# A change to a kernel

A Trainium2 kernel in raw Bass. Each change is traced through the code before it is run; then its result is given, and at the end why.

## The inputs

From the reference program:

~~~python
D_MODEL = 1024
BATCH = 1
SEQ = 512
DEPTH = 2
N_META = 16
ROPE_THETA = 500000.0
EPS = 1e-6
Q_BLOCK = 128
CHUNK = 128
NEG = -1e30
MLA_HEADS = 8
MLA_NOPE = 64
MLA_ROPE = 32
MLA_QK = MLA_NOPE + MLA_ROPE
MLA_V = 64
MLA_Q_RANK = 384
MLA_KV_RANK = 256
SSD_HEADS = 8
SSD_HEAD_DIM = 64
SSD_INNER = SSD_HEADS * SSD_HEAD_DIM
SSD_GROUPS = 2
SSD_STATE = 64
SSD_CONV = 5
SSD_CONV_CH = SSD_INNER + 2 * SSD_GROUPS * SSD_STATE
DIFF_HEADS = 4
DIFF_QK = 64
DIFF_V = 2 * DIFF_QK
DIFF_ROPE = DIFF_QK // 4
MLSTM_HEADS = 4
MLSTM_QK = 64
MLSTM_V = 128
D_MIX = MLA_HEADS * MLA_V + SSD_INNER + DIFF_HEADS * DIFF_V + MLSTM_HEADS * MLSTM_V
D_FF = -(-8 * D_MODEL // (3 * 256)) * 256
IN_COLS = sum(IN_SPLITS)
kernel_name = 'hybrid_mla_ssd_diff_mlstm_encoder'
~~~

The reference program's inputs, by name, type and shape:

~~~text
x: float32 [1, 512, 1024]
meta_tokens: float32 [16, 1024]
attn_norm_g: float32 [2, 1024]
w_in: float32 [2, 1024, 5056]
mla_q_norm_g: float32 [2, 384]
mla_kv_norm_g: float32 [2, 256]
mla_w_uq: float32 [2, 384, 768]
mla_w_ukv: float32 [2, 256, 1024]
mla_q_head_g: float32 [2, 96]
mla_k_head_g: float32 [2, 96]
mla_out_g: float32 [2, 512]
ssd_conv_w: float32 [2, 5, 768]
ssd_conv_b: float32 [2, 768]
ssd_dt_bias: float32 [2, 2, 8]
ssd_a_log: float32 [2, 2, 8]
ssd_d: float32 [2, 8]
ssd_norm_g: float32 [2, 512]
diff_q_head_g: float32 [2, 64]
diff_k_head_g: float32 [2, 64]
diff_lambda: float32 [2, 4, 64]
diff_out_g: float32 [2, 128]
mlstm_i_bias: float32 [2, 2, 4]
mlstm_f_bias: float32 [2, 2, 4]
mlstm_out_g: float32 [2, 128]
w_out: float32 [2, 2048, 1024]
ffn_norm_g: float32 [2, 1024]
w_ffn_in: float32 [2, 1024, 5632]
w_ffn_out: float32 [2, 2816, 1024]
~~~

## The kernel

This version passes the check below. Parts that the changes do not touch are left out, as marked.

~~~python
from contextlib import ExitStack
import numpy as np
import concourse.bass as bass
from concourse import mybir
FP32 = mybir.dt.float32
FP32R = mybir.dt.float32r
ALU = mybir.AluOpType
ACT = mybir.ActivationFunctionType
AX = mybir.AxisListType
DEPTH, D_MODEL, N_META, SEQ = 2, 1024, 16, 512
EPS, NEG = 1e-6, -1e30
P = 128
T = N_META + SEQ
HALF = T // 2
KD = D_MODEL // P
TILES = [(i * P, min(P, T - i * P)) for i in range(-(-T // P))]
NT = len(TILES)
# ... lines 18 to 23 stand in the diff
ML_H, ML_QK, ML_V = 4, 64, 128
D_FF = 2816
KF = D_FF // P
KM = 16
XS, BM, CM, MISC, ZT, MO, DQ, DK, MQ, MK, MV, CQ, CKV, DV = 0, 4, 5, 6, 7, 11, 15, 19, 23, 25, 27, 31, 34, 36
N_IN = 40
G_SSD, G_ML = 15, 31
SLOT = KD * P
S_OUT1, S_OUT2 = N_IN, N_IN + KD
# ... lines 33 to 35 left out
RAW = 2
PARTS = 2
N_RAW = N_SLOT + 1
UQ_HEADS = 3
G_OUT1, G_OUT2, G_FIN, G_FOUT = N_IN, N_IN + KD, N_IN + 2 * KD, N_IN + 2 * KD + 2 * KF
N_GROUP = G_FOUT + KD
# ... lines 42 to 45 left out
NDEC = 2 * SSD_H + 2 * ML_H
C_ML, C_DT, C_NM = 2 * SSD_H, NDEC, NDEC + 2 * SSD_H
NCOL = C_NM + 2 * ML_H
def layout(fields):
    at, out = 0, {}
    for name, n in fields:
# ... lines 52 to 58 stand in the diff
                         ("conv_w", 6 * TAPS), ("conv_b", 6), ("ssd_g", 4), ("ssd_d", SSD_H), ("dq_g", 1), ("dk_g", 1),
                         ("diff_out_g", 1), ("ml_out_g", 1), ("bias", 1), ("a_log", 1), ("i_bias", 1), ("lam", 4 * DIFF_QK),
                         ("lambda_init", 2)])
STEPS_SSD, STEPS_ML, STEPS = 2 * SSD_H * NT, 2 * ML_H * NT, 2 * (SSD_H + ML_H) * NT
N_ATT_M = MLA_H * NT
N_ATT = N_ATT_M + 2 * DIFF_H * NT
SQ_D, SQ_S, SQ_C, SQ_M = 0, 8, 12, 17
N_SQ = SQ_M + 2 * MLA_H
RS_A, RS_D, RS_S, RS_C, RS_M, RS_F = 0, 1, 9, 10, 12, 12 + 2 * MLA_H
N_RS = RS_F + 1
JOB_UNITS = {4: (SQ_C, 3, RS_C), 6: (SQ_C + 3, 2, RS_C + 1)}
# ... lines 70 to 72 left out
        self.sem, self.per = sem, per
    def at(self, layer, k):
        return layer * self.per + k
def trunk(nc, x_t, w_stream, w_heads, params, consts, out):
    ctx = ExitStack()
    with ctx:
        def sb(name, shape, dtype=FP32):
# ... lines 80 to 82 left out
        def signal(name, per):
            return Signal(ctx.enter_context(nc.semaphore(name)), per)
        h = sb("h", [P, KD, T])
        proj_at = nc.sbuf_base
        proj = sb("proj", [P, N_IN * T])
        proj_r = overlaid("proj_r", [P, N_IN * T], FP32R, proj_at)
        mix = sb("mix", [P, KM * T], FP32R)
        raw = sb("raw", [P, RAW, SLOT])
        parts_at = nc.sbuf_base
        parts = sb("parts", [P, PARTS, 2, SLOT], FP32R)
        w_head = overlaid("w_head", [P, 4, SLOT], FP32, parts_at)
# ... lines 94 to 98 left out
        rstd = sb("rstd", [P, T])
# ... lines 100 to 102 left out
        qh = sb("qh", [P, 2, WIDE])
        kh = sb("kh", [P, 2, T])
# ... lines 105 to 108 left out
        con = sb("con", [P, N_CONST])
# ... lines 110 to 124 left out
        pb = ctx.enter_context(nc.psum_tensor("pb", [P, 8, 512], FP32))
        def C(name, rows_=slice(0, P)):
            return con[rows_, CONST[name][0]:CONST[name][1]]
# ... lines 128 to 130 left out
        def tile_of(buf, k, a=0, b=T, rows_=slice(0, P)):
            return buf[rows_, k * T + a:k * T + b]
        def halves(ap):
            return ap.rearrange("p (a b) -> p a b", b=HALF)
        def pair(p, rows_=slice(0, P)):
            return pb[rows_, 2 * p:2 * p + 2, 0:HALF]
# ... lines 137 to 155 left out
        def mixed_parts(k):
            return tile_of(mix, k), tile_of(proj_r, MIXED[k])
        def act_parts(k):
            lead = tile_of(proj_r, k if k < DQ else k + KM)
# ... lines 160 to 163 left out
        def mask(d, j):
# ... lines 165 to 171 left out
            v = u - 2 * SSD_H
            return v // 2, v % 2, 2 * SSD_H + (v % 2) * ML_H + v // 2
# ... lines 174 to 201 stand in the diff
        def bank_pair(g):
            if G_SSD <= g < G_ML:
# ... lines 204 to 211 left out
        const_in = signal("const_in", 0)
        table_in = signal("table_in", 0)
# ... lines 214 to 216 left out
        cleared = signal("cleared", 0)
        loaded = [signal(f"loaded{s}", 0) for s in range(RAW)]
        head_in = [signal(f"head_in{s}", 1) for s in range(4)]
# ... lines 220 to 222 left out
        mixed = signal("mixed", KM)
        w_used = signal("w_used", N_SLOT)
        evac = signal("evac", N_GROUP)
# ... lines 226 to 231 left out
        rs_ready = signal("rs_ready", N_RS)
        rs_used = signal("rs_used", 8 + 1 + 2 + 2 * MLA_H)
# ... lines 234 to 240 left out
        rows_ready = signal("rows_ready", 1)
        rows_split = signal("rows_split", 2)
# ... lines 243 to 250 stand in the diff
        tr_evac = signal("tr_evac", 7 * NT)
        cb_ps = signal("cb_ps", 2 * NT)
# ... lines 253 to 267 left out
        p_ps = signal("p_ps", 2 * MLA_H)
# ... lines 269 to 283 left out
        dve_chain = signal("dve_chain", 0)
# ... lines 285 to 287 left out
        def _(sp):
            for k in range(KD):
# ... lines 290 to 305 stand in the diff
                    for c in range(4):
                        sp.dma_start(w_head[:, c, :], w_heads[4 * l + c, :, :]).then_inc(head_in[c].sem, 16)
            for k in range(KD):
                sp.wait_ge(evac.sem, evac.at(DEPTH - 1, G_FOUT + k + 1))
                sp.dma_start(out[:, k, :], h[:, k, N_META:T]).then_inc(stored.sem, 16)
            sp.wait_ge(stored.sem, 16 * KD)
        @block.gpsimd
        def _(pool):
            nc.gpsimd.memset(v_tok[:, :], 0.0).then_inc(cleared.sem, 1)
            nc.gpsimd.memset(mbuf[:, :, :], 0.0).then_inc(cleared.sem, 1)
# ... lines 316 to 322 stand in the diff
                pool.wait_ge(lead_ready.sem, n + 1)
                nc.gpsimd.tensor_tensor(parts[:, n % PARTS, 1, :], w, parts[:, n % PARTS, 0, :].bitcast(FP32),
                                        ALU.subtract).then_inc(split.sem, 1)
            def mixed_split(l, k):
                lead, other = mixed_parts(k)
                nc.gpsimd.tensor_copy(lead, tile_of(proj, MIXED[k])).then_inc(mixed_lead.sem, 1)
                pool.wait_ge(mixed_lead.sem, mixed_lead.at(l, k + 1))
                nc.gpsimd.tensor_tensor(other, tile_of(proj, MIXED[k]), lead.bitcast(FP32), ALU.subtract).then_inc(mixed.sem, 1)
            for l in range(DEPTH):
                for s in range(N_SLOT):
                    rest(l, s)
# ... lines 334 to 345 stand in the diff
                    if MO + 1 <= s < MO + 5:
                        f = s - MO - 1
                        pool.wait_ge(o_tanh.sem, o_tanh.at(l, f + 1))
                        nc.gpsimd.tensor_scalar(tile_of(proj, MO + f), tile_of(proj, MO + f), 0.5, 0.5,
                                                ALU.mult, ALU.add).then_inc(o_sig.sem, 1)
                    if s == N_IN - 1:
                        pool.wait_ge(w_used.sem, w_used.at(l, N_IN))
                        pool.wait_ge(rs_used.sem, rs_used.at(l, 9))
# ... lines 354 to 360 left out
                        nc.gpsimd.tensor_tensor(tile_of(proj, DQ + t), tile_of(proj, DQ + t), C("cos_d"),
                                                ALU.mult).then_inc(qcos.sem, 1)
        @block.tensor
        def _(pe):
            def product(p, lhs_t, rhs, start, stop, rows_=slice(0, P)):
                for a in range(2):
                    last = nc.tensor.matmul(pb[rows_, 2 * p + a, 0:HALF], lhs_t, rhs[:, a * HALF:(a + 1) * HALF],
                                            start=start, stop=stop)
                return last
# ... lines 370 to 375 left out
                product(0, C("ones"), rstd2, True, True).then_inc(res_sum.sem, 1)
# ... lines 377 to 396 left out
            def beside(l, g, j, operand, chunks):
                if chunks[j][0] == 0 and chunks[j][1] > 0:
                    pe.wait_ge(evac.sem, evac.at(l, g))
                split_product(l, g, *chunks[j], operand)
# ... lines 401 to 410 left out
            def out_transposes(l, idx, src, i):
                b = 4 + idx % 2
                pe.wait_ge(tr_evac.sem, tr_evac.at(l, max(idx - 1, 0)))
                for f in range(4):
                    last = src(b, f, i)
                last.then_inc(tr_ready.sem, 1)
# ... lines 417 to 419 left out
                    return nc.tensor.transpose(pb[0:w, b, f * P:(f + 1) * P], tile_of(proj, tile0 + f, a, a + w), C("ident"))
                return one
            def to_features(buf):
                def one(b, f, i):
                    w = TILES[i][1]
# ... lines 425 to 432 stand in the diff
                        for k in range(KD):
# ... lines 434 to 444 stand in the diff
                    nc.tensor.matmul(o, kh[0:NDEC, 1, a:a + w], C("lin_i", slice(0, NDEC)), start=False, stop=False)
                    last = nc.tensor.matmul(o, mbuf[0:NDEC, 1, a:a + w], C("lin_sp", slice(0, NDEC)), start=False, stop=True)
                last.then_inc(cols_ps.sem, 1)
# ... lines 448 to 460 left out
                for u in range(2 * SSD_H):
                    hd, d, _ = unit(u)
                    if d == 0:
                        pe.wait_ge(y_evac.sem, y_evac.at(l, max(hd - 1, 0)))
                    for j, (_, kw) in enumerate(TILES):
# ... lines 466 to 469 left out
                        for i in blocks:
                            last = nc.tensor.matmul(pb[:, 6 + hd % 2, i * SSD_P:(i + 1) * SSD_P],
# ... lines 472 to 482 left out
                            product(1, C("perm_d"), tile_of(proj, DQ + u - 4), True, True).then_inc(rot_ready.sem, 1)
# ... lines 484 to 511 left out
                for n in range(STEPS_ML):
# ... lines 513 to 521 left out
                    for i in (range(j, NT) if d == 0 else range(j + 1)):
                        first = (j == 0 and i in (0, 3)) if d == 0 else (i, j) in ((0, 0), (3, 3))
                        c = (i % 3) * (ML_V + 1)
                        last = nc.tensor.matmul(pb[:, 4 + i // 3, c:c + ML_V + 1],
# ... lines 526 to 539 left out
                pe.wait_ge(loaded[n_uv % RAW].sem, 16 * (n_uv // RAW + 1))
                w_uv = raw[:, n_uv % RAW, :]
                pe.wait_ge(nd_evac.sem, nd_evac.at(l, 2 * ML_H))
                pe.wait_ge(rs_used.sem, rs_used.at(l, 11))
                def v_product(i):
                    a, wd = TILES[i]
                    pe.wait_ge(v_ready.sem, v_ready.at(l, max(i - 1, 0)))
                    for c in range(2):
                        last = nc.tensor.matmul(pb[0:wd, 4 + i % 2, 0:512], tile_of(proj, CKV + c, a, a + wd),
# ... lines 549 to 579 stand in the diff
                    if n < N_ATT_M and i == 0:
                        pe.wait_ge(roped.sem, roped.at(l, 8 + 2 * hd + 2))
                    product(n % 2, q, k, True, True).then_inc(s_ps.sem, 1)
                def turn(n):
# ... lines 584 to 587 left out
                    nc.tensor.transpose(pb[0:w, TAIL_O, 0:P], ebuf[:, n % 2, a:a + w], C("ident")).then_inc(tail_ps.sem, 1)
                    pe.wait_ge(pt_main.sem, pt_main.at(l, n))
                    for j, (a, w) in enumerate(TILES[:-1]):
                        last = nc.tensor.transpose(pb[:, TURN, j * P:(j + 1) * P], ebuf[:, n % 2, a:a + w], C("ident"))
                    last.then_inc(t_ps.sem, 1)
                def values(n):
                    _, _, v, dv, _, _, _ = att(n)
# ... lines 595 to 597 left out
                    for j, (_, w) in enumerate(TILES):
                        last = nc.tensor.matmul(pb[:, TAIL_O, P:P + dv], mbuf[0:w, n % 2, j * P:(j + 1) * P],
# ... lines 600 to 605 left out
                def first_prep(stage, hd):
                    pe.wait_ge(evac.sem, evac.at(l, N_IN))
# ... lines 608 to 611 left out
                for n in range(N_ATT_M):
                    hd, i = n // NT, n % NT
                    if n + 1 < N_ATT_M:
# ... lines 615 to 630 stand in the diff
                pe.wait_ge(tr_evac.sem, tr_evac.at(l, TR_OA + NT))
                scores(N_ATT_M)
                for n in range(N_ATT_M, N_ATT):
# ... lines 634 to 641 stand in the diff
                beside(l, G_OUT2 - 1, 0, mixed_parts, ((0, KD),))
                pe.wait_ge(o_evac.sem, o_evac.at(l, N_ATT))
# ... lines 644 to 647 left out
                pe.wait_ge(p_ready.sem, p_ready.at(l, N_ATT))
                pe.wait_ge(evac.sem, evac.at(l, G_OUT2))
# ... lines 650 to 670 left out
        def _(act):
            chained = [0]
            def link(ins):
                chained[0] += 1
                ins.then_inc(act_chain.sem, 1)
                act.wait_ge(act_chain.sem, chained[0])
# ... lines 677 to 717 left out
            def lead(l, s):
                l, s = l + s // N_SLOT, s % N_SLOT
                if l == DEPTH:
                    return
                n, r = l * N_SLOT + s, l * N_RAW + s + (s >= N_IN)
                act.wait_ge(loaded[r % RAW].sem, 16 * (r // RAW + 1))
                if n >= PARTS:
                    act.wait_ge(w_used.sem, n - PARTS + 1)
                if s == N_IN:
                    act.wait_ge(p_ps.sem, p_ps.at(l, 2 * MLA_H))
                nc.scalar.activation(parts[:, n % PARTS, 0, :], raw[:, r % RAW, :], ACT.Copy).then_inc(lead_ready.sem, 1)
            act.wait_ge(par_in.sem, 16)
            act.wait_ge(eps_ready.sem, 1)
            for l in range(DEPTH):
                if l == 0:
                    nc.scalar.preload_act_table_set("natural_log_exp_and_others")
# ... lines 734 to 741 stand in the diff
                    if g < G_SSD:
                        lead(l, g + 1)
                    if 0 <= g - 2 < 6:
                        f = g - 2
                        act.wait_ge(conv_ready.sem, conv_ready.at(l, f + 1))
                        nc.scalar.activation(tile_of(proj, f), kh[:, f % 2, :], ACT.Silu).then_inc(conv_act.sem, 1)
# ... lines 748 to 788 left out
                for n in range(STEPS_SSD, STEPS):
# ... lines 790 to 797 left out
                    if (v, j) == (4, 2):
                        act.wait_ge(rs_used.sem, rs_used.at(l, 9))
                        rsqrt(l, SQ_C + 3, 3, Q_RANK, rstd2)
                    if (v, j) == (6, 2):
                        act.wait_ge(rs_used.sem, rs_used.at(l, 10))
                        rsqrt(l, SQ_C + 5, 3, KV_RANK, rstd2)
                    if j == 1:
                        lead(l, G_ML + v + 1)
# ... lines 806 to 825 stand in the diff
                    if n + 1 < N_ATT_M:
# ... lines 827 to 846 stand in the diff
                out_squares(l, 2 * NT, o_dif)
                out_rstd(l, 2, DIFF_H)
                lead(l, S_OUT2 + 1)
                for k in range(KD):
                    lead(l, S_OUT2 + k + 2)
                    act.wait_ge(evac.sem, evac.at(l, G_OUT2 + k + 1))
# ... lines 853 to 869 left out
        def _(dve):
            chained = [0]
            def link(ins):
                chained[0] += 1
                ins.then_inc(dve_chain.sem, 1)
                dve.wait_ge(dve_chain.sem, chained[0])
            def gains(l, k, name, dst):
                lead, rest = dst(k)
# ... lines 878 to 896 left out
            def residual(l, g, k):
                dve.wait_ge(w_used.sem, w_used.at(l, slot_end(g)))
                nc.vector.tensor_tensor(halves(h[:, k, :]), halves(h[:, k, :]), pair(bank_pair(g)), ALU.add).then_inc(evac.sem, 1)
            def conv(l, f):
# ... lines 901 to 906 left out
                for s in shifts:
                    a, b = max(0, -s), T - max(0, s)
                    ins = nc.vector.scalar_tensor_tensor(out=acc[:, a:b], in0=src[:, a + s:b + s],
# ... lines 910 to 915 left out
            def normed(l, src, gain, rows_=slice(0, P), count=True):
                ins = nc.vector.scalar_tensor_tensor(out=src, in0=src, scalar=gain, in1=rstd2[rows_, :], op0=ALU.mult, op1=ALU.mult)
# ... lines 918 to 929 left out
            def exponents(l, n):
# ... lines 931 to 941 left out
                if (lo, hi) == (0, T):
                    ins = nc.vector.scalar_tensor_tensor(out=halves(e[:, 0:T]), in0=pair(0, rw), scalar=cols[rw, j, r:r + 1],
                                                         in1=halves(m), op0=ALU.add, op1=ALU.min)
                else:
                    for a, b in runs:
                        ins = nc.vector.scalar_tensor_tensor(out=e[:, a - lo:b - lo],
# ... lines 948 to 973 left out
            def ml_unit(l, v):
# ... lines 975 to 982 left out
                for i in range(NT):
# ... lines 984 to 987 left out
                    else:
                        ins = nc.vector.scalar_tensor_tensor(out=o, in0=num, scalar=den2[:, i:i + 1], in1=o, op0=ALU.mult, op1=ALU.add)
# ... lines 990 to 1017 left out
            def att_out(l, n):
                _, _, _, dv, _, i, hd = att(n)
# ... lines 1020 to 1022 left out
                src = pb[:, TAIL_O, P:P + dv]
# ... lines 1024 to 1026 left out
                else:
                    o = o_dif[:, i, (hd // 2) * dv:(hd // 2 + 1) * dv]
                    if hd % 2 == 0:
                        dve.wait_ge(o_ps.sem, o_ps.at(l, n + 1))
                        nc.vector.tensor_scalar(o, src, r, None, ALU.mult).then_inc(o_evac.sem, 1)
                    else:
                        link(nc.vector.tensor_tensor(r, r, neg_lam[:, :], ALU.mult))
                        dve.wait_ge(o_evac.sem, o_evac.at(l, n - NT + 1))
                        dve.wait_ge(o_ps.sem, o_ps.at(l, n + 1))
# ... lines 1036 to 1042 stand in the diff
                for k in range(KD):
                    if l == 0:
                        dve.wait_ge(x_in[k].sem, 16)
                    else:
                        dve.wait_ge(evac.sem, evac.at(l - 1, G_FOUT + k + 1))
# ... lines 1048 to 1054 left out
                for g in range(G_SSD):
# ... lines 1056 to 1059 left out
                    if g == MISC:
                        dve.wait_ge(table_in.sem, 16)
                        dve.wait_ge(evac.sem, evac.at(l, MISC + 1))
                        nc.vector.tensor_scalar(ebuf[d24, 0, :], tile_of(proj, MISC, rows_=d24), par_at(l, "bias", rows_=d24),
                                                C("sign", d24), ALU.add, ALU.mult).then_inc(dec_u.sem, 1)
                        lam = par_at(l, "lam", 0, 4 * DIFF_QK).rearrange("p (a b) -> p a b", b=DIFF_QK)
                        link(nc.vector.tensor_tensor(lam_p[:, :, :], lam[:, 0:4:2, :], lam[:, 1:4:2, :], ALU.mult))
# ... lines 1067 to 1072 stand in the diff
                        link(nc.vector.scalar_tensor_tensor(out=sp, in0=u, scalar=0.0, in1=ln, op0=ALU.max, op1=ALU.add))
                        link(nc.vector.tensor_scalar(dec, sp, ea[d24, :], -1.0, ALU.mult, ALU.mult))
                        link(nc.vector.tensor_copy(ig, tile_of(proj, MISC, rows_=slice(32, 32 + NDEC))))
                        link(nc.vector.tensor_scalar(ig, ig, par_at(l, "i_bias", rows_=d24), None, ALU.add))
# ... lines 1077 to 1118 left out
                        nc.vector.tensor_tensor(halves(sines), pair(1), halves(C("sin_d")), ALU.mult).then_inc(rot_used.sem, 1)
# ... lines 1120 to 1139 left out
                for n in range(STEPS_SSD, STEPS):
# ... lines 1141 to 1152 left out
                    if v - 1 in JOB_UNITS and j == 1:
                        s0, tiles, norm = JOB_UNITS[v - 1]
                        dve.wait_ge(rs_ready.sem, rs_ready.at(l, norm + 1))
                        t0, gain = (CQ, "q_g") if norm == RS_C else (CKV, "kv_g")
# ... lines 1157 to 1159 left out
                scale_out(l, N_IN - 2, tile_of(proj, N_IN - 2))
                out_sums(l, 0, ML_H)
                scale_out(l, N_IN - 1, tile_of(proj, N_IN - 1))
                def value(i):
# ... lines 1164 to 1191 stand in the diff
                                                              op0=ALU.mult, op1=ALU.mult)
                    if i == 0:
                        dve.wait_ge(o_sig.sem, o_sig.at(l, 4))
                    from_transposes(l, TR_OM + i, feature_block(proj, MO, i), i, True, gate)
                def value_and_scales(i):
# ... lines 1197 to 1202 stand in the diff
                    hd, i = n // NT, n % NT
# ... lines 1204 to 1221 stand in the diff
                    from_transposes(l, TR_OA + i, feature_block(proj, CQ, i), i, True, by_gain)
                row_max(l, N_ATT_M)
                for n in range(N_ATT_M, N_ATT):
# ... lines 1225 to 1232 stand in the diff
                att_out(l, N_ATT - 1)
                out_sums(l, 2, DIFF_H)
# ... lines 1235 to 1250 left out
                for j in range(KF):
# ... lines 1252 to 1259 left out
                    lead, rest = act_parts(j)
                    link(nc.vector.tensor_copy(lead, prod))
                    nc.vector.tensor_tensor(rest, prod, lead.bitcast(FP32), ALU.subtract).then_inc(act_ready.sem, 1)
# ... lines 1263 to 1266 left out
def _columns():
    cq, ckv, kr, z = 0, 384, 640, 672
# ... lines 1269 to 1278 stand in the diff
    heads = np.zeros((DEPTH, 4, P, SLOT), f)
    cols = _columns()
    v_at = N_IN
    order = np.r_[4:8, 12:16, 0:4, 8:12]
    for l in range(DEPTH):
        wi = np.concatenate([w_in[l], np.zeros((D_MODEL, 1), f)], 1)[:, cols]
        tiles = lambda w, kt: w.reshape(kt, P, -1, P).transpose(2, 1, 0, 3)
        ws[l, 0:N_IN] = tiles(wi, KD).reshape(N_IN, P, SLOT)
# ... lines 1287 to 1296 stand in the diff
        fi = tiles(w_fi[l], KD).reshape(2, KF, P, SLOT)
        dense[S_FIN:S_FOUT] = fi.transpose(1, 0, 2, 3).reshape(2 * KF, P, SLOT)
        fo = tiles(w_fo[l], KF).reshape(KD, P, KF * P)
# ... lines 1300 to 1303 left out
def _params(a):
    f = np.float32
    out = np.zeros((P, DEPTH, N_PARAM), f)
    def put(name, v, rows_=P):
        s, e = PARAM[name]
        for l in range(DEPTH):
            out[0:rows_, l, s:e] = v(l)
    tiled = lambda x, n: x.reshape(n, P).T
    put("attn_g", lambda l: tiled(a["attn_norm_g"][l], KD))
# ... lines 1313 to 1320 stand in the diff
    put("ssd_g", lambda l: tiled(a["ssd_norm_g"][l], 4))
    put("ssd_d", lambda l: np.broadcast_to(a["ssd_d"][l][None], (P, SSD_H)))
    put("dq_g", lambda l: np.concatenate([a["diff_q_head_g"][l]] * 2)[:, None])
# ... lines 1324 to 1334 left out
def _rope(rot, starts):
    f = np.float32
    r = rot // 2
    inv = (1.0 / (f(500000.0) ** (np.arange(0, rot, 2, dtype=f) / f(rot)))).astype(f)
    ang = (np.arange(T, dtype=f)[:, None] * inv[None, :]).astype(f)
    c, s = np.cos(ang).astype(f).T, np.sin(ang).astype(f).T
    cos, sin, perm = np.ones((P, T), f), np.zeros((P, T), f), np.zeros((P, P), f)
    for a in starts:
        cos[a:a + r], cos[a + r:a + rot] = c, c
        sin[a:a + r], sin[a + r:a + rot] = s, s
        for k in range(r):
            perm[a + r + k, a + k] = -1.0
            perm[a + k, a + r + k] = 1.0
    return cos, sin, perm
def _constants():
    f = np.float32
    out = np.zeros((P, N_CONST), f)
    def put(name, v):
        s, e = CONST[name]
        out[0:v.shape[0], s:e] = v
    put("ones", np.ones((P, P), f))
    put("ident", np.eye(P, dtype=f))
    put("ones_h", np.kron(np.eye(2, dtype=f), np.ones((64, 64), f)))
    key, query = np.arange(P)[:, None], np.arange(P)[None, :]
# ... lines 1359 to 1366 stand in the diff
        back = r // SSD_H if r < C_ML else (r - C_ML) // ML_H
        sel[(BW if back else FW) + r, r] = 1.0
# ... lines 1369 to 1378 left out
def kernel(**inputs):
# ... lines 1380 to 1383 left out
    stream, heads = _weights(a["w_in"], a["mla_w_uq"], a["mla_w_ukv"], a["w_out"], a["w_ffn_in"], a["w_ffn_out"])
# ... lines 1385 to 1398 left out
~~~

## The check

Each version is built for the chip and then run in the instruction-level simulator with its race detector on. The run must end, and the outputs must be finite and agree with the reference within bounds. A version can fail by a data race, a semaphore race, a deadlock, NaN or inf, wrong values, a read of memory that it has not written, or a refusal by the build. The simulator fills memory that was never written with NaN and refuses most reads of bytes that still belong to an earlier tile. The race detector takes semaphore waits and drains, with what follows from them, as order. Queue order serves between TensorE's matmuls and transposes, except in the row-tile case below; on another engine it does not order a compute instruction's write after an earlier compute instruction's read, whatever the distance. It also counts as data races, when nothing orders them, two engines on one PSUM bank and 32-partition quadrant, reads included; two matmuls from different row tiles of one tiling mode into one bank and quadrant; and two Pool instructions in which different Q7 cores both read or both write the same 16 partitions, the cores being counted from each operand's start partition. A wait on an engine's compute instruction covers its earlier compute instructions. Most reads of SBUF or PSUM bytes last written under another tensor's name are refused, padding included.

## Change 1, to the kernel above

~~~diff
--- before.py
+++ after.py
@@ -18,6 +18,7 @@
 WIDE = NT * P
 MLA_H, MLA_NOPE, MLA_ROPE, MLA_V = 8, 64, 32, 64
 MLA_QK = MLA_NOPE + MLA_ROPE
+MLA_ROWS = MLA_NOPE + 48
 Q_RANK, KV_RANK = 384, 256
 SSD_H, SSD_P, SSD_G, SSD_N, TAPS = 8, 64, 2, 64, 5
 DIFF_H, DIFF_QK, DIFF_V, DIFF_ROPE = 4, 64, 128, 16
@@ -52,7 +53,7 @@
         out[name] = (at, at + n)
         at += n
     return out, at
-CONST, N_CONST = layout([("ones", P), ("ident", P), ("mask", 6 * P), ("ones_h", P), ("perm_d", P), ("perm_m", P), ("cos_d", T), ("sin_d", T),
+CONST, N_CONST = layout([("ones", P), ("ident", P), ("mask", 6 * P), ("ones_h", P), ("perm_d", P), ("cos_d", T), ("sin_d", T),
                          ("cos_m", T), ("sin_m", T), ("rowsel", NDEC), ("lin_rs", NCOL), ("lin_i", NCOL), ("lin_sp", NCOL),
                          ("sign", 1)])
 PARAM, N_PARAM = layout([("attn_g", KD), ("ffn_g", KD), ("q_g", 3), ("kv_g", 2), ("qh_g", 1), ("kh_g", 1), ("mla_out_g", 4),
@@ -174,28 +175,28 @@
         def att(n):
             if n < N_ATT_M:
                 hd, i = n // NT, n % NT
-                return (qh[0:MLA_QK, hd % 2, i * P:(i + 1) * P], kh[0:MLA_QK, hd % 2, :],
+                return (qh[0:MLA_ROWS, hd % 2, i * P:(i + 1) * P], kh[0:MLA_ROWS, hd % 2, :],
                         lambda j: v_mla[0:TILES[j][1], j, hd * MLA_V:(hd + 1) * MLA_V], MLA_V, MLA_QK ** -0.5, i, hd)
             hd, i = (n - N_ATT_M) // NT, (n - N_ATT_M) % NT
             r = slice(64 * (hd % 2), 64 * (hd % 2) + 64)
             return (tile_of(proj, DQ + hd // 2, i * P, (i + 1) * P, r), tile_of(proj, DK + hd // 2, rows_=r),
                     lambda j: v_dif[0:TILES[j][1], j, (hd // 2) * DIFF_V:(hd // 2 + 1) * DIFF_V], DIFF_V, DIFF_QK ** -0.5, i, hd)
         def out1_part(n):
-            m, tiles = n - N_ATT_M, (KD - 2) * KD
-            a, b = m * tiles // (N_ATT - N_ATT_M), (m + 1) * tiles // (N_ATT - N_ATT_M)
-            return 1 + a // KD, a % KD, a % KD + b - a
-        def prepare(prep, n, stages=range(6)):
+            if n < N_ATT_M:
+                return (0, n - (N_ATT_M - KD)) if n >= N_ATT_M - KD else None
+            return 2 + (n - N_ATT_M) // KD, (n - N_ATT_M) % KD
+        def prepare(prep, n, stages=range(5)):
             hd, i = n // NT, n % NT
-            stage, ahead = ((2, 1), (4, 1), (5, 1), (0, 2), (1, 2))[i]
+            stage, ahead = ((3, 1), (4, 1), (0, 2), (1, 2), (2, 2))[i]
             if hd + ahead < MLA_H and stage in stages:
                 prep(stage, hd + ahead)
         def opening(value, turned_out, prep):
-            order = [value, value, prep, value, prep, value, prep, value, prep, turned_out, turned_out, prep,
-                     turned_out, turned_out, prep, turned_out, prep, prep]
+            order = [value, value, prep, prep, value, value, prep, value, prep, turned_out, turned_out, prep,
+                     turned_out, turned_out, prep, prep, turned_out, prep]
             for k, step in enumerate(order):
                 c = order[:k].count(step)
                 if step == prep:
-                    step(c % 6, c // 6)
+                    step(c % NT, c // NT)
                 else:
                     step(c)
         TURN, TAIL_O = 4, 5
@@ -243,8 +244,8 @@
         cols_ps = signal("cols_ps", 1)
         cols_ready = signal("cols_ready", 1)
         enm_ready = signal("enm_ready", 1)
-        rot_ready = signal("rot_ready", 8 + 2 * MLA_H)
-        rot_used = signal("rot_used", 8 + 2 * MLA_H)
+        rot_ready = signal("rot_ready", 8)
+        rot_used = signal("rot_used", 8)
         roped = signal("roped", 8 + 2 * MLA_H)
         qcos = signal("qcos", 8)
         tr_ready = signal("tr_ready", 7 * NT)
@@ -290,16 +291,18 @@
                 sp.dma_start(h[:, k, :], x_t[:, k, :]).then_inc(x_in[k].sem, 16)
                 if k == 0:
                     sp.dma_start(par[:, :, :], params).then_inc(par_in.sem, 16)
-                    sp.dma_start(con[:, 0:2 * P], consts[:, 0:2 * P]).then_inc(const_in.sem, 16)
+                    for n in range(RAW):
+                        sp.dma_start(raw[:, n, :], w_stream[n, :, :]).then_inc(loaded[n].sem, 16)
+            sp.dma_start(con[:, 0:2 * P], consts[:, 0:2 * P]).then_inc(const_in.sem, 16)
+            sp.dma_start(con[:, 2 * P:N_CONST], consts[:, 2 * P:N_CONST]).then_inc(table_in.sem, 16)
             def released(r):
                 l, s = r // N_RAW, r % N_RAW
                 return (v_ps.sem, v_ps.at(l, NT)) if s == N_IN else (split.sem, split.at(l, s + 1 if s < N_IN else s))
             for n in range(DEPTH * N_RAW):
                 l, s = n // N_RAW, n % N_RAW
-                if n == RAW:
-                    sp.dma_start(con[:, 2 * P:N_CONST], consts[:, 2 * P:N_CONST]).then_inc(table_in.sem, 16)
-                if n >= RAW:
-                    sp.wait_ge(*released(n - RAW))
+                if n < RAW:
+                    continue
+                sp.wait_ge(*released(n - RAW))
                 sp.dma_start(raw[:, n % RAW, :], w_stream[n, :, :]).then_inc(loaded[n % RAW].sem, 16)
                 if s == N_IN:
                     sp.wait_ge(w_used.sem, w_used.at(l, N_IN))
@@ -316,7 +319,6 @@
             nc.gpsimd.memset(qh[:, :, :], 0.0).then_inc(cleared.sem, 1)
             nc.gpsimd.memset(cols[:, :, :], 0.0).then_inc(cleared.sem, 1)
             nc.gpsimd.memset(o_tok[:, :, :], 0.0).then_inc(cleared.sem, 1)
-            pool.wait_ge(table_in.sem, 16)
             def rest(l, s):
                 n = l * N_SLOT + s
                 w = raw[:, raw_slot(l, s), :]
@@ -334,12 +336,13 @@
                     if s == G_SSD:
                         lead, other = tile_of(proj_r, BM), tile_of(proj_r, CM)
                         if l == 0:
+                            pool.wait_ge(table_in.sem, 16)
                             nc.gpsimd.tensor_copy(sel_r[:, :], C("rowsel"))
                         pool.wait_ge(cb_ps.sem, cb_ps.at(l, 2 * NT))
                         nc.gpsimd.tensor_copy(lead, rows).then_inc(rows_split.sem, 1)
                         pool.wait_ge(rows_split.sem, rows_split.at(l, 1))
                         nc.gpsimd.tensor_tensor(other, rows, lead.bitcast(FP32), ALU.subtract).then_inc(rows_split.sem, 1)
-                    if s == S_OUT1 + 1:
+                    if s == S_OUT1 + 2:
                         pool.wait_ge(tr_evac.sem, tr_evac.at(l, TR_OA + NT))
                         for k in range(KD, KD + 4):
                             mixed_split(l, k)
@@ -425,8 +428,6 @@
                     return nc.tensor.transpose(pb[:, b, f * P:f * P + w], buf[0:w, i, f * P:(f + 1) * P],
                                                C("ident")[0:w, 0:w])
                 return one
-            pe.wait_ge(const_in.sem, 16)
-            pe.wait_ge(cleared.sem, 5)
             for l in range(DEPTH):
                 for g in range(G_SSD):
                     if g == 0:
@@ -434,11 +435,13 @@
                             pe.wait_ge(xg_ready.sem, xg_ready.at(l, k + 1))
                             pe.wait_ge(evac.sem, evac.at(l, 0))
                             split_product(l, 0, k, k + 1, xg_parts)
+                        pe.wait_ge(const_in.sem, 16)
                         residual_sum(l, 1)
                     else:
                         dense(l, g, xg_parts)
                 pe.wait_ge(evac.sem, evac.at(l, G_SSD))
                 pe.wait_ge(rows_ready.sem, rows_ready.at(l, 1))
+                pe.wait_ge(cleared.sem, 5)
                 for i, (a, w) in enumerate(TILES):
                     o = pb[0:w, 7, i * NCOL:(i + 1) * NCOL]
                     nc.tensor.matmul(o, rows[:, a:a + w], C("lin_rs"), start=True, stop=False)
@@ -549,31 +552,29 @@
                                                 w_uv[:, c * 512:(c + 1) * 512], start=(c == 0), stop=(c == 1))
                     last.then_inc(v_ps.sem, 1)
                 def prep(stage, hd):
-                    side, what = stage // 3, stage % 3
+                    side = stage // 3
                     e = 2 * hd + side
-                    rws = slice(0, MLA_QK)
-                    if what == 0:
-                        pe.wait_ge(rot_used.sem, rot_used.at(l, 8 + e))
+                    rws = slice(0, MLA_ROWS)
+                    if stage in (0, 3):
                         pe.wait_ge(rs_ready.sem, rs_ready.at(l, RS_M + e))
-                        c_w = 0 if side else 1 + hd // UQ_HEADS
-                        pe.wait_ge(head_in[c_w].sem, 16 * (l + 1))
-                        if side == 0:
-                            w, m, n, t0 = w_head[:, c_w, :], MLA_QK, 3, CQ
-                            o = (hd % UQ_HEADS) * 3 * MLA_QK
-                        else:
-                            w, m, n, t0 = w_head[:, c_w, :], MLA_NOPE, 2, CKV
-                            o = hd * 2 * MLA_NOPE
-                        for c in range(n):
-                            last = product(3, w[:, o + c * m:o + (c + 1) * m], tile_of(proj, t0 + c), c == 0, c == n - 1,
-                                           slice(0, m))
+                    if stage == 0:
+                        pe.wait_ge(head_in[1 + hd // UQ_HEADS].sem, 16 * (l + 1))
+                    if stage in (0, 1):
+                        w = w_head[:, 1 + hd // UQ_HEADS, :]
+                        o = (hd % UQ_HEADS) * 3 * MLA_ROWS
+                        for c in ((0,), (1, 2))[stage]:
+                            last = product(3, w[:, o + c * MLA_ROWS:o + (c + 1) * MLA_ROWS], tile_of(proj, CQ + c), c == 0, c == 2, rws)
+                        if stage == 1:
+                            last.then_inc(p_ps.sem, 1)
+                    elif stage == 3:
+                        pe.wait_ge(head_in[0].sem, 16 * (l + 1))
+                        for c in range(2):
+                            o = (2 * hd + c) * MLA_NOPE
+                            last = product(3, w_head[:, 0, o:o + MLA_NOPE], tile_of(proj, CKV + c), c == 0, c == 1, slice(0, MLA_NOPE))
                         last.then_inc(p_ps.sem, 1)
-                    elif what == 1:
+                    else:
                         pe.wait_ge(p_copy.sem, p_copy.at(l, e + 1))
                         norm_sum(l, SQ_M + e, 1, 3, rws)
-                    else:
-                        pe.wait_ge(rs_used.sem, rs_used.at(l, 11 + e + 1))
-                        product(3, C("perm_m", rws)[:, 0:MLA_QK], (qh, kh)[side][rws, hd % 2, 0:T], True, True,
-                                rws).then_inc(rot_ready.sem, 1)
                 def scores(n):
                     q, k, _, _, _, i, hd = att(n)
                     pe.wait_ge(p_ready.sem, p_ready.at(l, max(n - 1, 0)))
@@ -615,16 +616,17 @@
                         scores(n + 1)
                     turn(n)
                     prepare(prep, n)
+                    if out1_part(n):
+                        g, k = out1_part(n)
+                        pe.wait_ge(mixed.sem, mixed.at(l, KD))
+                        beside(l, G_OUT1 + g, 0, mixed_parts, ((k, k + 1),))
                     if n >= 1:
                         values(n - 1)
-                    if i == 0 and hd + 1 < MLA_H:
-                        prep(3, hd + 1)
                 values(N_ATT_M - 1)
                 pe.wait_ge(o_evac.sem, o_evac.at(l, N_ATT_M))
                 for i in range(NT):
                     out_transposes(l, TR_DV + i, to_tokens(DV), i)
-                pe.wait_ge(mixed.sem, mixed.at(l, KD))
-                beside(l, G_OUT1, 0, mixed_parts, ((0, KD),))
+                beside(l, G_OUT1 + 1, 0, mixed_parts, ((0, KD),))
                 for i in range(NT):
                     pe.wait_ge(oscaled.sem, oscaled.at(l, NT + i + 1))
                     out_transposes(l, TR_OA + i, to_features(o_tok), i)
@@ -634,8 +636,8 @@
                     if n + 1 < N_ATT:
                         scores(n + 1)
                     turn(n)
-                    g, a, b = out1_part(n)
-                    beside(l, G_OUT1 + g, 0, mixed_parts, ((a, b),))
+                    g, k = out1_part(n)
+                    beside(l, G_OUT1 + g, 0, mixed_parts, ((k, k + 1),))
                     if n > N_ATT_M:
                         values(n - 1)
                 values(N_ATT - 1)
@@ -734,8 +736,8 @@
                     for k in range(KD):
                         act.wait_ge(x_in[k].sem, 16)
                         residual_square(l, 0, k)
-                    lead(l, 0)
-                    lead(l, 1)
+                        if k < PARTS:
+                            lead(l, k)
                 residual_rstd(l, 0)
                 nc.scalar.preload_act_table_set("silu_and_others")
                 for g in range(1, G_SSD + 1):
@@ -806,20 +808,20 @@
                 act.wait_ge(nd_evac.sem, nd_evac.at(l, 2 * ML_H))
                 out_squares(l, 0, o_ml)
                 out_rstd(l, 0, ML_H)
-                rws = slice(0, MLA_QK)
+                rws = slice(0, MLA_ROWS)
                 def prep(stage, hd):
-                    side, what = stage // 3, stage % 3
+                    side = stage // 3
                     e = 2 * hd + side
-                    if what == 0:
+                    if stage in (1, 3):
                         act.wait_ge(p_copy.sem, p_copy.at(l, e + 1))
                         act.wait_ge(sq_used.sem, sq_used.at(l, SQ_M + e - 1))
                         nc.scalar.activation(sq[rws, (SQ_M + e) % 2, :], (qh, kh)[side][rws, hd % 2, 0:T],
                                              ACT.Square).then_inc(sq_ready.sem, 1)
-                    elif what == 1:
+                    elif stage in (2, 4):
                         act.wait_ge(rs_used.sem, rs_used.at(l, 11 + e))
                         rsqrt(l, SQ_M + e + 1, 3, MLA_QK, rstd2, rws)
-                for s in range(8):
-                    prep(s % 6, s // 6)
+                for s in range(NT + 3):
+                    prep(s % NT, s // NT)
                 softmax(l, 0)
                 for n in range(N_ATT_M):
                     hd, i = n // NT, n % NT
@@ -827,20 +829,19 @@
                         softmax(l, n + 1)
                     turned(l, n)
                     prepare(prep, n)
-                    if i == 0 and hd + 1 < MLA_H:
-                        prep(3, hd + 1)
-                    if hd == MLA_H - 1 and i in (1, 2):
-                        lead(l, S_OUT1 + i - 1)
+                    if n in (N_ATT_M - KD - 2, N_ATT_M - KD - 1):
+                        lead(l, S_OUT1 + n - (N_ATT_M - KD - 2))
                 act.wait_ge(o_evac.sem, o_evac.at(l, N_ATT_M))
                 out_squares(l, NT, o_tok)
                 out_rstd(l, 1, 1)
+                lead(l, S_OUT1 + 2)
                 softmax(l, N_ATT_M)
                 for n in range(N_ATT_M, N_ATT):
                     if n + 1 < N_ATT:
                         softmax(l, n + 1)
                     turned(l, n)
-                    g, a, b = out1_part(n)
-                    if a == 0:
+                    g, k = out1_part(n)
+                    if k == 0:
                         lead(l, S_OUT1 + g + 1)
                 lead(l, S_OUT2)
                 act.wait_ge(o_evac.sem, o_evac.at(l, N_ATT))
@@ -1036,7 +1037,6 @@
                         nc.vector.scalar_tensor_tensor(out=o, in0=src, scalar=r, in1=o, op0=ALU.mult, op1=ALU.add).then_inc(o_evac.sem, 1)
             nc.vector.memset(eps[:, :], EPS).then_inc(eps_ready.sem, 1)
             dve.wait_ge(par_in.sem, 16)
-            dve.wait_ge(cleared.sem, 5)
             for l in range(DEPTH):
                 if l:
                     dve.wait_ge(w_used.sem, w_used.at(l, 0))
@@ -1067,6 +1067,7 @@
                         nc.vector.reduce_sum(lam_s[:, :], lam_p[:, :, :], axis=AX.X).then_inc(lam_sum.sem, 1)
                     if g == MISC + 3:
                         dve.wait_ge(conv_act.sem, conv_act.at(l, 6))
+                        dve.wait_ge(cleared.sem, 5)
                         dve.wait_ge(dec_ln.sem, dec_ln.at(l, 1))
                         u, ln = ebuf[d24, 0, :], ebuf[d24, 1, :]
                         dec, sp, ig = kh[d24, 0, :], mbuf[d24, 1, 0:T], kh[d24, 1, :]
@@ -1164,28 +1165,30 @@
                     w = TILES[i][1]
                     dve.wait_ge(v_ps.sem, v_ps.at(l, i + 1))
                     nc.vector.tensor_copy(v_mla[0:w, i, :], pb[0:w, 4 + i % 2, :]).then_inc(v_ready.sem, 1)
-                rws, kr = slice(0, MLA_QK), slice(MLA_NOPE, MLA_QK)
+                rws, kr = slice(0, MLA_ROWS), slice(MLA_NOPE, MLA_ROWS)
                 def prep(stage, hd):
-                    side, what = stage // 3, stage % 3
+                    side = stage // 3
                     e = 2 * hd + side
                     buf = (qh, kh)[side]
-                    if what == 0:
+                    if stage in (1, 3):
                         dve.wait_ge(s_ps.sem, s_ps.at(l, max(hd - 1, 0) * NT))
                         dve.wait_ge(p_ps.sem, p_ps.at(l, e + 1))
                         if side == 1:
                             nc.vector.tensor_copy(buf[kr, hd % 2, 0:T], tile_of(proj, MISC, rows_=kr))
-                        m = slice(0, MLA_QK if side == 0 else MLA_NOPE)
+                        m = slice(0, MLA_ROWS if side == 0 else MLA_NOPE)
                         nc.vector.tensor_copy(halves(buf[m, hd % 2, 0:T]), pair(3, m)).then_inc(p_copy.sem, 1)
                         dve.wait_ge(p_copy.sem, p_copy.at(l, e + 1))
-                    elif what == 1:
+                    elif stage in (2, 4):
                         dve.wait_ge(rs_ready.sem, rs_ready.at(l, RS_M + e + 1))
                         normed(l, buf[rws, hd % 2, 0:T], par_at(l, ("qh_g", "kh_g")[side], rows_=rws), rws)
-                    else:
-                        dve.wait_ge(rot_ready.sem, rot_ready.at(l, 8 + e + 1))
-                        t0, src = rstd[kr, :], buf[kr, hd % 2, 0:T]
-                        nc.vector.tensor_tensor(halves(t0), pair(3, kr), halves(C("sin_m", kr)), ALU.mult).then_inc(rot_used.sem, 1)
+                        dve.wait_ge(rs_used.sem, rs_used.at(l, 11 + e + 1))
+                        half = MLA_ROPE // 2
+                        first, second = slice(MLA_NOPE, MLA_NOPE + half), slice(96, 96 + half)
+                        src = buf[kr, hd % 2, 0:T]
+                        nc.vector.tensor_tensor(rstd[second, :], buf[first, hd % 2, 0:T], C("sin_m", first), ALU.mult)
+                        link(nc.vector.tensor_tensor(rstd[first, :], buf[second, hd % 2, 0:T], C("sin_m", second), ALU.mult))
                         link(nc.vector.tensor_tensor(src, src, C("cos_m", kr), ALU.mult))
-                        nc.vector.tensor_tensor(src, src, t0, ALU.add).then_inc(roped.sem, 1)
+                        nc.vector.tensor_tensor(src, src, rstd[kr, :], ALU.add).then_inc(roped.sem, 1)
                 def mlstm_turned(i):
                     def gate(dst, src):
                         return nc.vector.scalar_tensor_tensor(out=dst, in0=src, scalar=par_at(l, "ml_out_g"), in1=dst,
@@ -1197,6 +1200,7 @@
                     value(i)
                     if i == 1:
                         out_scales(l, 0, ML_H, o_ml)
+                link(nc.vector.memset(rstd[64:96, :], 0.0))
                 opening(value_and_scales, mlstm_turned, prep)
                 row_max(l, 0)
                 for n in range(N_ATT_M):
@@ -1204,18 +1208,17 @@
                     if n + 1 < N_ATT_M:
                         row_max(l, n + 1)
                     turned_tail(l, n)
-                    prepare(prep, n, (0, 2, 5))
+                    prepare(prep, n, (1, 3))
                     if n >= 1:
                         att_out(l, n - 1)
-                    prepare(prep, n, (1, 4))
-                    if i == 0 and hd + 1 < MLA_H:
-                        prep(3, hd + 1)
+                    prepare(prep, n, (2, 4))
                 att_out(l, N_ATT_M - 1)
+                residual(l, G_OUT1, 0)
                 for i in range(NT):
                     from_transposes(l, TR_DV + i, v_dif[0:TILES[i][1], i, :], i, op=copy)
                 out_sums(l, 1, 1)
                 out_scales(l, 1, 1, o_tok)
-                residual(l, G_OUT1, 0)
+                residual(l, G_OUT1 + 1, 1)
                 for i in range(NT):
                     def by_gain(dst, src, i=i):
                         return nc.vector.tensor_tensor(dst, src, par_at(l, "mla_out_g", 0, 4).unsqueeze(2).to_broadcast([P, 4, TILES[i][1]]), ALU.mult)
@@ -1225,8 +1228,8 @@
                     if n + 1 < N_ATT:
                         row_max(l, n + 1)
                     turned_tail(l, n)
-                    g, a, b = out1_part(n)
-                    if b == KD:
+                    g, k = out1_part(n)
+                    if k == KD - 1:
                         residual(l, G_OUT1 + g, g)
                     if n > N_ATT_M:
                         att_out(l, n - 1)
@@ -1269,10 +1272,13 @@
     xbc, dt, dq = 1184, 1952, 1968
     dk, dv, mq, mk, mv, mo, mi, mf = 2480, 2992, 3504, 3760, 4016, 4528, 5040, 5048
     run = lambda a, n: list(range(a, a + n))
-    misc = run(dt, 16) + run(mf, 8) + [-1] * 8 + [-1] * 16 + run(mi, 8) + [-1] * 8 + run(kr, 32) + [-1] * 32
+    misc = run(dt, 16) + run(mf, 8) + [-1] * 8 + [-1] * 16 + run(mi, 8) + [-1] * 8 + run(kr, 16) + [-1] * 16 + run(kr + 16, 16) + [-1] * 16
     return np.array(run(xbc, 768) + misc + run(z, 512) + run(mo, 512) + run(dq, 512) + run(dk, 512) + run(mq, 256)
                     + run(mk, 256) + run(mv, 512) + run(cq, 384) + run(ckv, 256) + run(dv, 512))
-_HEAD = np.array(list(range(MLA_ROPE, MLA_QK)) + list(range(MLA_ROPE)))
+_HALF = MLA_ROPE // 2
+_HEAD = np.array(list(range(MLA_ROPE, MLA_QK)) + list(range(_HALF)) + [MLA_QK] * 16 + list(range(_HALF, MLA_ROPE)))
+def _padded(x):
+    return np.concatenate([x, np.zeros(x.shape[:-1] + (1,), x.dtype)], -1)[..., _HEAD]
 def _weights(w_in, w_uq, w_ukv, w_out, w_fi, w_fo):
     f = np.float32
     ws = np.zeros((DEPTH, N_RAW, P, SLOT), f)
@@ -1287,10 +1293,10 @@
         kv = w_ukv[l].reshape(2, P, MLA_H, MLA_NOPE + MLA_V)
         ws[l, v_at] = kv[..., MLA_NOPE:].transpose(1, 0, 2, 3).reshape(P, SLOT)
         heads[l, 0] = kv[..., :MLA_NOPE].transpose(1, 2, 0, 3).reshape(P, SLOT)
-        uq = w_uq[l].reshape(3, P, MLA_H, MLA_QK)[..., _HEAD].transpose(2, 1, 0, 3).reshape(MLA_H, P, 3 * MLA_QK)
+        uq = _padded(w_uq[l].reshape(3, P, MLA_H, MLA_QK)).transpose(2, 1, 0, 3).reshape(MLA_H, P, 3 * MLA_ROWS)
         for hd in range(MLA_H):
-            o = (hd % UQ_HEADS) * 3 * MLA_QK
-            heads[l, 1 + hd // UQ_HEADS, :, o:o + 3 * MLA_QK] = uq[hd]
+            o = (hd % UQ_HEADS) * 3 * MLA_ROWS
+            heads[l, 1 + hd // UQ_HEADS, :, o:o + 3 * MLA_ROWS] = uq[hd]
         dense = ws[l, v_at + 1 - N_IN:]
         wo = tiles(w_out[l], KM)[:, :, order].reshape(KD, P, 2, SLOT)
         dense[S_OUT1:S_OUT2], dense[S_OUT2:S_FIN] = wo[:, :, 0], wo[:, :, 1]
@@ -1313,8 +1319,8 @@
     put("ffn_g", lambda l: tiled(a["ffn_norm_g"][l], KD))
     put("q_g", lambda l: tiled(a["mla_q_norm_g"][l], 3))
     put("kv_g", lambda l: tiled(a["mla_kv_norm_g"][l], 2))
-    put("qh_g", lambda l: a["mla_q_head_g"][l][_HEAD][:, None], MLA_QK)
-    put("kh_g", lambda l: a["mla_k_head_g"][l][_HEAD][:, None], MLA_QK)
+    put("qh_g", lambda l: _padded(a["mla_q_head_g"][l])[:, None], MLA_ROWS)
+    put("kh_g", lambda l: _padded(a["mla_k_head_g"][l])[:, None], MLA_ROWS)
     put("mla_out_g", lambda l: tiled(a["mla_out_g"][l], 4))
     put("conv_w", lambda l: a["ssd_conv_w"][l].reshape(TAPS, 6, P).transpose(2, 1, 0).reshape(P, 6 * TAPS))
     put("conv_b", lambda l: tiled(a["ssd_conv_b"][l], 6))
@@ -1359,8 +1365,10 @@
     put("mask", np.concatenate([np.where(query >= key, 0, NEG), np.zeros((P, 4 * P)), np.where(query <= key, 0, NEG)], 1).astype(f))
     cos, sin, perm = _rope(DIFF_ROPE, (0, 64))
     put("cos_d", cos), put("sin_d", sin), put("perm_d", perm)
-    cos, sin, perm = _rope(MLA_ROPE, (MLA_NOPE,))
-    put("cos_m", cos), put("sin_m", sin), put("perm_m", perm)
+    cos, sin, _ = _rope(MLA_ROPE, (MLA_NOPE,))
+    for a, b, t in ((64, 64, 1.0), (96, 80, -1.0)):
+        out[a:a + 16, slice(*CONST["cos_m"])] = cos[b:b + 16]
+        out[a:a + 16, slice(*CONST["sin_m"])] = sin[b:b + 16] if t > 0 else np.negative(sin[b:b + 16])
     FW, BW, MF, MB = 0, 32, 64, 96
     sel, rs, ig, sp = (np.zeros((P, n), f) for n in (NDEC, NCOL, NCOL, NCOL))
     for r in range(NDEC):
~~~

### Trace

1. Hunks in order.
 - MLA_ROWS = 112; `perm_m` leaves the constants.
 - `att` slices 112 rows. `out1_part`, `prepare` and `opening` are rescheduled from six to five stages.
 - `rot_ready`/`rot_used` shrink to 8.
 - SP: raw slots 0 and 1 load after x[0]; `con` loads last.
 - Pool: the `table_in` wait moves, and the second mixed half moves to S_OUT1+2.
 - PE: the `const_in` and `cleared` waits move, prep stages are rewritten, and out group 0 is spread over n = 32..39 (`beside`).
 - ACT: leads, stages and the S_OUT1 leads move.
 - DVE: the `cleared` wait moves, rope is done by two partition-shifted multiplies into `rstd`, and `rstd[64:96]` gets a memset.
 - Host: padded columns, gains and tables.

2. Host layout. `_HEAD` has 64+16+16+16 = 112 entries; index 96 is the appended zero column. `misc` sums to 16+8+8+16+8+8+16+16+16+16 = 128, with the rope halves at rows 64 and 96. A head takes 3*112 = 336 columns and three heads take 1008, within SLOT = 1024. The layout closes.

3. Rope signs. Old `perm` gives out[first] = -x2 and out[second] = x1. The new code writes `rstd[second]` = x1*sin_m[64:80] (positive) and `rstd[first]` = x2*sin_m[96:112] (negated). Cosine rows 64..79 and 96..111 are filled and rows 80..95 are zero. Both inputs of each multiply start in one quadrant (64 with 64, 96 with 96), so the Trainium skill's two-quadrant hazard for Vector inputs does not arise. `kr` is 48 rows from 64. Rows 80..95 of `rstd` are zero from the memset. The values agree.

4. Is `rstd` rewritten for the next head before the last add has read it? The add increments `roped`. The next stage 1 or 3 has `dve.wait_ge(p_copy.sem, p_copy.at(l, e + 1))` on a later DVE instruction, which covers it. Inside one rope, `rs_used` at 11+e+1 covers `normed`, and `link` on the second multiply covers the first. Closed.

5. Startup. `loaded[0]` and `loaded[1]` each get 16 before the loop, which skips n < 2, so the counts are unchanged. ACT does lead 0 after x[0] and lead 1 after x[1]; both loads precede x[1] in the queue. PE reads `ones` first in `residual_sum`, after the moved `const_in` wait. Table constants on PE follow `rows_ready`, from DVE after its `table_in` wait. Pool waits for the table at G_SSD. DVE waits for `cleared` before writing `mbuf` at MISC+3, and PE before `cols`. No deadlock shows.

6. Opening counts: value 5, turned_out 5, prep 8; ACT runs NT+3 = 8 preps. Steps c%5, c//5 give head 0 stages 0..4 and head 1 stages 0..2. `prepare` then does stage 3 at i=0 and 4 at i=1 for hd+1, and 0, 1, 2 at i=2, 3, 4 for hd+2. Every stage occurs once.

7. Does stage 1 of head hd+2 overwrite `qh` while head hd still scores? DVE waits `s_ps` at (hd+1)*NT. PE issues `scores(n + 1)` for i=4 in iteration i=3 before its prep, so that count is reached without a cycle. Closed. PE stages 0 and 3 write pair 3 after `rs_ready` at RS_M+e, meaning the previous rsqrt has read pair 3. Closed.

8. Group partition: n = 32..39 gives (0, 0..7), group 1 is whole, n = 40..79 gives groups 2..6, and group 7 is the last `beside`. Each residual has its place: after MLA for 0, then 1, then k == 7. The coverage is right.

9. Banks for group 0 in the MLA phase. Scores use pairs 0 and 1, TURN is bank 4, TAIL_O is bank 5, and prep uses pair 3 (banks 6, 7). `bank_pair` is partly left out; out groups already run beside the diff scores, turns and values, so pair 3 is the one left for them. What orders the group's first write at n = 32 after the last prep reader of pair 3? The last prep is head 7 stage 4 at n = 31 (hd 6, i 1): PE `norm_sum(l, SQ_M + e, 1, 3, rws)`, then ACT `rsqrt(l, SQ_M + e + 1, 3, ...)` with e = 15.

10. PE waits printed between that norm_sum and the `beside` at n = 32:
 - `scores(33)` waits `p_ready` 32, that is softmax(31).
 - `turn(32)` waits `pt_main` 32, that is turn 31's copy. Its other waits are left out; needing softmax(32) would reach only an ACT instruction issued in iteration 31 before `turned` and `prepare`.
 - `mixed` at KD is a Pool count over finished mLSTM/SSD features.
 - `evac` at G_OUT1 was reached before the attention.
 - The weight for slot S_OUT1 is led on ACT at n = 30, since `n in (N_ATT_M - KD - 2, N_ATT_M - KD - 1)`; only the next slot's lead comes after the rsqrt of n = 31.
 
 The `rs_ready` wait of stages 0 and 3 has no counterpart here; `roped` for head 7 is waited only by `scores(35)`, at n = 34. On DVE, `att_out(30)` also precedes stage 4. So on the printed lines PE can write banks 6 and 7 while ACT reads them. The Trainium skill's PSUM page makes a PE write against a ScalarE access of one bank and quadrant a collision. The finding stands subject to the unseen body of `bank_pair` and the hidden waits in `turn`.

11. The added `link(nc.vector.memset(rstd[64:96, :], 0.0))`. What precedes it on DVE? `scale_out(l, N_IN - 1, ...)`, then only function definitions. `link` waits after the memset, not before. `scale_out` is left out; if it scales by `rstd` and ends with only an increment, its read is unordered with this write, and queue order does not serve on DVE. Previously the first rope write came after `p_copy`, `normed` and `rot_ready` waits. This is a second possible data race, met earlier than step 10 in the run.

12. Weighing. Values, layout, counts and liveness close. Two new accesses lack a printed ordering wait: the memset of `rstd` right after the last projection evacuation, and out group 0 entering pair 3 at n = 32 behind ACT's last rsqrt. Both belong to the same class. The memset comes first if `scale_out` reads `rstd`; otherwise the PSUM overlap is next. The forecast is a data race, with doubt left by the omitted helpers.

Verdict before the run: it fails with a data race (chance of passing: 30 in 100).

### Result

The version failed with a data race.

~~~text
RaceCondition: Single-core race (core 0)
WRITE(rstd) without proper synchronization with prior op READ(rstd) which is DVE instruction #552, but this WRITE is only synchronized with DVE instructions through #549.
Prior Instruction I-23688 : DVE TensorTensor wait:S[w_used]>=40 out=[dt.float32@proj_set+20592:[[21120, 128], [1, 528]]] in=[dt.float32@pb_set+3072:[[4096, 128], [512, 2], [1, 264]], dt.float32@rstd_set:[[528, 128], [1, 528]]] op=AluOpType.mult  update:S[evac]++1
Current Instruction I-23689 : DVE Memset out=[dt.float32@rstd_set+33792:[[528, 32], [1, 528]]] mode=Const constant=0  update:S[dve_chain]++1
~~~

## Trying a fix

Step 11 found it: memset I-23689 writes `rstd` while DVE #552, the product that increments `evac`, may still read it; DVE order reaches only #549. The memset needs `evac` at N_IN. Step 10's likely pair 3 overlap lacks a wait too, so `rs_ready` at RS_F is added.

~~~diff
--- before.py
+++ after.py
@@ -619,4 +619,5 @@
                     if out1_part(n):
                         g, k = out1_part(n)
+                        pe.wait_ge(rs_ready.sem, rs_ready.at(l, RS_F))
                         pe.wait_ge(mixed.sem, mixed.at(l, KD))
                         beside(l, G_OUT1 + g, 0, mixed_parts, ((k, k + 1),))
@@ -1201,4 +1202,5 @@
                     if i == 1:
                         out_scales(l, 0, ML_H, o_ml)
+                dve.wait_ge(evac.sem, evac.at(l, N_IN))
                 link(nc.vector.memset(rstd[64:96, :], 0.0))
                 opening(value_and_scales, mlstm_turned, prep)
~~~

The `evac` count includes #552, so the memset follows its read of `rstd`. RS_F is 28, the count after the rsqrt with e = 15; ACT issues it at n = 31 and needs from PE only work issued before the new wait at n = 32, so no cycle shows. The omitted bodies and the many moved waits leave room for a second fault that the first one hid, yet passing is more likely. Chance of passing: 77 in 100.

The patched version passed the check.

The run confirms that the patched version passes, though not on a chip. The `evac` wait cures the reported race. The memset could instead follow a `p_copy` wait in `prep`. The `rs_ready` wait rests on the left-out `bank_pair` and `turn`; no run tested it alone, so its need is unproven.

## Why change 1 failed

The check's rule decides: queue order on DVE does not order a write after an earlier read. Before the change the first printed DVE write into `rstd` in this phase was the rope's, after waits such as `dve.wait_ge(p_copy.sem, p_copy.at(l, e + 1))` on later DVE instructions.

By the Trainium skill's Vector-engine page, a model, an output that starts in another quadrant than the last output into that memory holds its instruction. The memset starts at partition 64, just after a product whose output starts at partition 0, so by that model a chip would hold it until the read is done even without the `evac` wait; the check does not count such a hold as order.

The trace in hindsight. Step 11 decided it, and it holds. It rested on the left-out body of `scale_out`; the message settles that doubt, since the call reads `rstd` and posts only an increment.

Steps 9 and 10 named a second possible fault, which rested on the left-out `bank_pair` and `turn`. The failing run stopped before reaching it. The patched version waits there for 12 + 16 = 28, the last head norm, so the pass does not show whether that PSUM race fires without the wait.

To carry over. When a change adds a write to a scratch buffer at the head of a phase, find the last readers of its bytes, those on the same engine included, and a semaphore wait or drain before the write that covers them; a wait placed after the new instruction does not.
